# A change to a kernel

A Trainium2 kernel in raw Bass. Each change is traced through the code before it is run; then its result is given, and at the end why.

## The inputs

From the reference program:

~~~python
D_MODEL = 2048
BATCH = 1
SEQ = 256
DEPTH = 1
N_META = 16
D_MIX = D_MODEL
DA_HEADS = 8
DA_HEAD_DIM = 64
DA_WIDTH = DA_HEADS * 2 * DA_HEAD_DIM
GLA_HEADS = 4
GLA_WIDTH = D_MIX - DA_WIDTH
GLA_HEAD_V = GLA_WIDTH // GLA_HEADS
GLA_KEY_WIDTH = GLA_WIDTH // 2
GLA_HEAD_K = GLA_KEY_WIDTH // GLA_HEADS
GLA_GATE_RANK = 16
GLA_GATE_NORM = 16.0
GLA_CHUNK = 64
Q_BLOCK = 128
D_FF = 5632
CONV_W = 3
EPS = 1e-6
IN_SPLITS = (DA_WIDTH, DA_WIDTH, DA_WIDTH, GLA_KEY_WIDTH, GLA_KEY_WIDTH, GLA_WIDTH, GLA_WIDTH, GLA_GATE_RANK)
IN_COLS = sum(IN_SPLITS)
kernel_name = "hymba_diffattn_gla_convffn_trunk"
_drawn_inputs = setup_inputs
def setup_inputs(seed: int = 0) -> dict:
    key = jax.random.key(seed)
    ks = jax.random.split(key, 20)
    f32 = jnp.float32
    def nrm(k, shape, scale):
        return jax.random.normal(k, shape, f32) * scale
    def gain(k, shape):
        return 1.0 + 0.05 * jax.random.normal(k, shape, f32)
    return {
        "x": nrm(ks[0], (BATCH, SEQ, D_MODEL), 1.0),
        "meta_tokens": nrm(ks[1], (N_META, D_MODEL), 1.0),
        "pre_mix_g": gain(ks[2], (DEPTH, D_MODEL)),
        "w_in": nrm(ks[3], (DEPTH, D_MODEL, IN_COLS), D_MODEL ** -0.5),
        "da_lambda": nrm(ks[4], (DEPTH, 4, DA_HEAD_DIM), 0.1),
        "da_subln_g": gain(ks[5], (DEPTH, 2 * DA_HEAD_DIM)),
        "gla_gate_w2": nrm(ks[6], (DEPTH, GLA_GATE_RANK, GLA_KEY_WIDTH), GLA_GATE_RANK ** -0.5),
        "gla_gate_b": nrm(ks[7], (DEPTH, GLA_KEY_WIDTH), 0.01),
        "gla_norm_g": gain(ks[8], (DEPTH, GLA_HEAD_V)),
        "w_out": nrm(ks[9], (DEPTH, D_MIX, D_MODEL), D_MIX ** -0.5),
        "post_mix_g": gain(ks[10], (DEPTH, D_MODEL)),
        "pre_ffn_g": gain(ks[11], (DEPTH, D_MODEL)),
        "w_up": nrm(ks[12], (DEPTH, D_MODEL, 2 * D_FF), D_MODEL ** -0.5),
        "conv_w": nrm(ks[13], (DEPTH, CONV_W, 2 * D_FF), CONV_W ** -0.5),
        "conv_b": nrm(ks[14], (DEPTH, 2 * D_FF), 0.01),
        "w_down": nrm(ks[15], (DEPTH, D_FF, D_MODEL), D_FF ** -0.5),
        "post_ffn_g": gain(ks[16], (DEPTH, D_MODEL)),
    }
def setup_inputs(seed=0):
    import zlib
    import numpy as np
    out = dict(_drawn_inputs(seed))
    spreads = {}
    factors = {'da_lambda': 133.296, 'gla_gate_b': 26.087, 'conv_b': 7.014}
    for name, (base, spread) in spreads.items():
        noise = np.random.default_rng([zlib.crc32(name.encode()), seed]).standard_normal(out[name].shape)
        drawn = base * np.exp(spread * noise) if base else spread * noise
        out[name] = __import__('jax').numpy.asarray(drawn.astype(out[name].dtype))
    for name, factor in factors.items():
        out[name] = (out[name] * factor).astype(out[name].dtype)
    return out
~~~

## The kernel

This version passes the check below. Parts that the changes do not touch are left out, as marked.

~~~python
# ... lines 1 to 5 stand in the diff
ACT = mybir.ActivationFunctionType
AX = mybir.AxisListType
F32 = mybir.dt.float32
F32R = mybir.dt.float32r
BF16 = mybir.dt.bfloat16
P = 128
EPS = 1e-6
MASKED = -1e30
BIGGEST = 3e38
CHUNK = 1024
RAW = 8
SPLIT = 4
STREAM_LEAD = 4
SIDE = 4
BANK = 512
def lo_on_vector(j):
    return j % 2 == 0
# ... lines 23 to 34 left out
    for name, at in (("c_scores", C_SLOT), ("c_T", C_T_SLOT), ("c_attend", C_ATTEND_SLOT), ("c_sums", C_SUMS_SLOT)):
# ... lines 36 to 62 left out
def k_lag(hd):
    return 4 if hd < 3 else 3
def o_lag(hd):
# ... lines 66 to 71 stand in the diff
    n_tok = features.shape[2]
    n_meta = n_tok - seq
    KT = d_model // P
    CONV_TAPS = 3
    Q0 = n_meta - (CONV_TAPS - 1)
    NQ = n_tok - Q0
    d_ff = w_down.shape[1]
    dh = da_lambda.shape[2]
# ... lines 80 to 88 left out
    NM = n_meta - Q0
    NF = d_ff // P
# ... lines 91 to 101 left out
    T_Q, T_K, T_V = 0, n_da, 2 * n_da
    T_QG, T_KG, T_VG, T_GG = 24, 28, 32, 40
    N_PROJ = 48
    pairs = []
# ... lines 106 to 114 left out
    N_UP = d_ff // 256
    UP1 = OUT1 + 8 * N_UP
    DOWN1 = UP1 + 2 * (d_ff // P)
    assert IN1 % RAW == OUT1 % RAW == UP1 % RAW == DOWN1 % RAW == 0
    N_BEFORE_UP = 2 * len(pairs) + KT
    N_OUT = (OUT1 - IN1) // RAW
    first_turn, turns = {}, 0
    for slot in range(IN1):
        for step in side_steps(slot, n_da, n_gla):
# ... lines 124 to 129 stand in the diff
        def sem(name):
            return ctx.enter_context(nc.semaphore(name))
        psum = ctx.enter_context(nc.psum_tensor("psum", [P, 8, BANK], F32))
        raw = sb("raw", [P, RAW, CHUNK])
        w_hi = sb("w_hi", [P, SPLIT, CHUNK], F32R)
        w_lo = sb("w_lo", [P, SPLIT, CHUNK], F32R)
        A_ROW = 288
        a_hi_rows = sb("a_hi", [P, KT, A_ROW], F32R)
        a_lo_rows = sb("a_lo", [P, KT, A_ROW], F32R)
        a_hi, a_lo = a_hi_rows[:, :, 0:n_tok], a_lo_rows[:, :, 0:n_tok]
        d_hi, d_lo = (rows[:].rearrange("p k t -> p (k t)")[:, 0:4 * seq].rearrange("p (s t) -> p s t", s=4)
                      for rows in (a_hi_rows, a_lo_rows))
        xT = sb("xT", [P, KT, n_tok])
        proj = sb("proj", [P, N_PROJ * n_tok])
# ... lines 144 to 180 left out
        c_p_blocks = sb("c_p_blocks", [P, 2, 4, NM])
        row_block = sb("row_block", [P, 4])
        m_rstd = sb("m_rstd", [P, n_gla * NM])
# ... lines 184 to 189 stand in the diff
        def tile(t, n=1):
            return proj[:, t * n_tok:(t + n) * n_tok]
        used = [0]
        def carve(words):
            used[0] += words
            assert used[0] <= TEMP
            return temp[:, used[0] - words:used[0]]
        G_PRE, G_POST, G_FFN, G_GATEB, G_NORM, G_SUB = 0, KT, 2 * KT, 3 * KT, 3 * KT + 4, 3 * KT + 6
# ... lines 198 to 235 left out
        assert used[0] == TEMP >= 3 * d_model
# ... lines 237 to 239 left out
        nat_junk = tile(8, KT)[:, 0:8 * BANK]
        act = proj[:, 0:NF * seq]
        CV0 = NF * seq
        u_sb = proj[:, CV0:CV0 + 2 * NQ].rearrange("p (m t) -> p m t", m=2)
# ... lines 244 to 256 stand in the diff
            sem(n) for n in ("gain_landed", "par_landed", "lam_landed", "w2_landed",
                             "tail_landed", "g_row_landed"))
        raw_landed = [sem(f"raw_landed{j}") for j in range(RAW)]
        hi_ready = sem("hi_ready")
        lo_ready_v = sem("lo_ready_v")
        lo_ready_p = sem("lo_ready_p")
        chunk_used = sem("chunk_used")
        tiles_evacuated = sem("tiles_evacuated")
        side_full = [sem(f"side_full{b}") for b in range(SIDE)]
        side_free = [sem(f"side_free{b}") for b in range(SIDE)]
        consts_made, par_ready = sem("consts_made"), sem("par_ready")
# ... lines 268 to 282 left out
        a_hi_ready = sem("a_hi_ready")
        a_ready = sem("a_ready")
        y_squared = sem("y_squared")
        y_summed, y_half_made, eps_made = sem("y_summed"), sem("y_half_made"), sem("eps_made")
        y_sums_full, y_root_made, y_rstd_made, row_full = (
            sem(n) for n in ("y_sums_full", "y_root_made", "y_rstd_made", "row_full"))
        y_scaled, x1_ready = sem("y_scaled"), sem("x1_ready")
        nat_full, nat_free, nat_squared = sem("nat_full"), sem("nat_free"), sem("nat_squared")
        row_copied = sem("row_copied")
        halo_summed, halo_full, x1_ms_ready, x1_root_made, x1_rstd_made, x1_row_full = (
            sem(n) for n in ("halo_summed", "halo_full", "x1_ms_ready", "x1_root_made", "x1_rstd_made", "x1_row_full"))
# ... lines 294 to 299 stand in the diff
                             "f_done", "f_done_p", "stored"))
        XT_PARTS = ((0, 2), (2, 4), (4, 8), (8, 12), (12, 16))
        PART_OF = {k0: n for n, (k0, _) in enumerate(XT_PARTS)}
        def lo_ready(j):
            return lo_ready_v if lo_on_vector(j) else lo_ready_p
        def load_chunk(sp, src, rev, j, first_round=False):
            if not first_round:
                sp.wait_ge(lo_ready(j), rev * 4 + (j // 2 - 3))
            dst = raw[:, j, :]
            if len(src.shape) == 3:
                dst = dst.rearrange("p (k n) -> p k n", k=4)
            sp.dma_start(dst, src).then_inc(raw_landed[j], 16)
        def split_hi(eng, rev, j, first=False):
            eng.wait_ge(raw_landed[j], rev * 16 + 16)
            if not first:
                eng.wait_ge(chunk_used, rev * RAW + (j - SPLIT + 1))
            eng.activation(w_hi[:, j % SPLIT, :], raw[:, j, :], ACT.Copy).then_inc(hi_ready, 1)
        def split_lo(eng, rev, j):
            eng.wait_ge(hi_ready, rev * RAW + (j + 1))
            eng.tensor_tensor(w_lo[:, j % SPLIT, :], raw[:, j, :], w_hi[:, j % SPLIT, :], ALU.subtract)\
               .then_inc(lo_ready(j), 1)
        def await_split(pe, rev, j):
            pe.wait_ge(lo_ready(j), rev * 4 + (j // 2 + 1))
        def project_chunk(pe, rev, j, bank, t0, t1, await_tile=None, k0=None):
            await_split(pe, rev, j)
            for kk in range(4):
                k = (4 * (j % 4) if k0 is None else k0) + kk
                if await_tile:
                    await_tile(k)
                for m in range(2):
                    cols = slice(kk * 2 * P + m * P, kk * 2 * P + (m + 1) * P)
                    for step, (w, a) in enumerate(((w_hi, a_hi), (w_lo, a_hi), (w_hi, a_lo))):
# ... lines 332 to 337 stand in the diff
            return 4 + turn(step, n) % SIDE
        def await_free(pe, step, n=0):
            if turn(step, n) >= SIDE:
                pe.wait_ge(side_free[turn(step, n) % SIDE], turn(step, n) // SIDE)
        def await_full(eng, step, n=0):
            eng.wait_ge(side_full[turn(step, n) % SIDE], turn(step, n) // SIDE + 1)
        def await_evacuated(eng, step, n=0):
            eng.wait_ge(side_free[turn(step, n) % SIDE], turn(step, n) // SIDE + 1)
# ... lines 346 to 350 left out
        SUMS = 260
        def nat_bank(n):
            return ROW_BANK if n == 7 else NAT_BANK
        def chain(eng, s):
            count = [0]
            def link(ins):
                count[0] += 1
                ins.then_inc(s, 1)
                eng.wait_ge(s, count[0])
# ... lines 360 to 371 left out
        def _(sp):
# ... lines 373 to 380 left out
            for c in range(4, IN1):
                col = pairs[c // 4][0]
# ... lines 383 to 389 left out
                if c == 6:
# ... lines 391 to 393 left out
                    sp.dma_start(par[:, KT:], columns[:, KT:]).then_inc(par_landed, 16)
            with sp.Fori(0, (OUT1 - IN1) // RAW) as i:
                for j in range(RAW):
                    cols = bass.ds(i * 4 * P + 2 * P * (j // 4), 2 * P)
                    load_chunk(sp, w_out_v[:, 4 * (j % 4):4 * (j % 4) + 4, cols], i + IN1 // RAW, j)
            for j in range(RAW):
                cols = slice(d_ff * (j % 2), d_ff * (j % 2) + 2 * P)
                load_chunk(sp, w_up_v[:, 4 * (j // 2):4 * (j // 2) + 4, cols], OUT1 // RAW, j)
            with sp.Fori(1, N_UP) as i:
# ... lines 403 to 421 stand in the diff
            def masked(t, value, pattern, base, mult, op, fill):
                link(pool.memset(t, value))
                return pool.affine_select(out=t, in_=t, compare_op=op, fill=fill, base=base, pattern=pattern,
# ... lines 425 to 429 left out
            pool.memset(eps[:], EPS).then_inc(eps_made, 1)
# ... lines 431 to 467 left out
            pool.wait_ge(lo_ready_p, (IN1 + STREAM_LEAD) // 2)
            with pool.Fori(0, (OUT1 - IN1) // RAW) as i:
                for j in range(RAW):
                    if not lo_on_vector(j):
                        split_lo(pool, i + (IN1 + j + STREAM_LEAD) // RAW, (j + STREAM_LEAD) % RAW)
            with pool.Fori(0, N_UP) as i:
# ... lines 474 to 490 stand in the diff
            copy = lambda dst, src: act_e.activation(dst, src, ACT.Copy)
            act_e.dma_start(xT[:, 0:2, :], features[:, 0:2, :]).then_inc(xT_landed[0], 16)
            act_e.dma_start(par[:, 0:KT], columns[:, 0:KT]).then_inc(gain_landed, 16)
            act_e.wait_ge(consts_made, 2)
            link(act_e.activation(root_junk[:], ones[:, 0:3], ACT.Sqrt))
            act_e.wait_ge(gain_landed, 16)
            for k in range(KT):
                if k in PART_OF:
                    act_e.wait_ge(xT_landed[PART_OF[k]], 16)
                if k % 4 == 2 and k > 4:
                    act_e.wait_ge(hi_ready, k // 4)
# ... lines 502 to 666 left out
            def natural(n):
                act_e.wait_ge(nat_full, n + 1)
                src = psum[:, nat_bank(n), :]
# ... lines 670 to 674 left out
            def conv_current(i, half, c_sb_new=False):
                for m in range(2):
                    t = 2 * half + m
                    act_e.wait_ge(tiles_evacuated, i * 4 + (N_BEFORE_UP + t + 1))
                    if not c_sb_new:
                        act_e.wait_ge(act_made, i * 2)
                    act_e.activation(c_sb[:, t, :], u_sb[:, m, NM:NQ], ACT.Identity,
                                     scale=tap(2, i * 2 + (m + NF * half)), bias=tap(3, i * 2 + (m + NF * half)))\
# ... lines 683 to 687 left out
            def up_iteration(i, last=False):
                for half in range(2):
                    for j in range(4 * half, 4 * half + 4):
# ... lines 691 to 702 stand in the diff
                up_hi(k)
            split_ahead_up(0, 0)
            up_hi(6)
# ... lines 706 to 731 left out
            act_e.activation(x1_rstd[0:NM, 2:3], psum[0:NM, NAT_BANK, SUMS:SUMS + 1], ACT.Sqrt, scale=1.0 / d_model,
                             bias=eps[0:NM])
# ... lines 734 to 744 left out
            split_ahead_up(1, 6)
            split_ahead_up(1, 7)
            conv_current(1, 1)
# ... lines 748 to 786 stand in the diff
            link = chain(dve, dve_chain)
            def x_lo(k):
                dve.wait_ge(x_hi_ready, k + 1)
                dve.scalar_tensor_tensor(out=a_lo[:, k, :], in0=xT[:, k, :], scalar=par_col(G_PRE + k), in1=a_hi[:, k, :],
                                         op0=ALU.mult, op1=ALU.subtract).then_inc(x_lo_ready, 1)
            def first_half_hi(half):
                dve.wait_ge(raw_landed[0] if half else first_landed, 16)
                cols = slice(half * BANK, (half + 1) * BANK)
                dve.tensor_copy(w_hi[:, 0, cols], raw[:, 0, cols]).then_inc(hi_ready if half else first_hi, 1)
# ... lines 796 to 806 left out
            def evacuate_pair(p, used):
                _, t0, kind = pairs[p]
                a = Q0 if kind == "q" else 0
                dve.wait_ge(chunk_used, used)
                for m in range(2):
                    dst, src = tile(t0 + m)[:, a:n_tok], psum[:, 2 * (p % 2) + m, 0:n_tok - a]
# ... lines 813 to 1128 left out
            def evacuate_up(i, half, used, u_sb_new=False, bank=0):
# ... lines 1130 to 1136 left out
                for m in range(2):
                    t = 2 * half + m
                    w = i * 2 + (m + NF * half)
                    dve.wait_ge(tiles_evacuated, i * 4 + (N_BEFORE_UP + t + 1))
                    dve.wait_ge(tap_done, i * 4 + (t + 1))
                    dve.scalar_tensor_tensor(out=c_sb[:, t, :], in0=u_sb[:, m, 1:1 + seq], scalar=tap(1, w),
                                             in1=c_sb[:, t, :], op0=ALU.mult, op1=ALU.add).then_inc(conv_step, 1)
                    dve.wait_ge(conv_step, i * 4 + (t + 1))
                    dve.scalar_tensor_tensor(out=c_sb[:, t, :], in0=u_sb[:, m, 0:seq], scalar=tap(0, w),
                                             in1=c_sb[:, t, :], op0=ALU.mult, op1=ALU.add).then_inc(conv_done, 1)
            def gate_up(i):
                for m in range(2):
                    dve.wait_ge(silu_done, i * 2 + (m + 1))
# ... lines 1150 to 1168 stand in the diff
            dve.tensor_reduce(x1_rstd[:, 0:2], x1_ss[:], AX.X, ALU.add).then_inc(x1_ms_ready, 1)
            split_ahead_up(1, 0)
            dve.wait_ge(x1_root_made, 1)
# ... lines 1172 to 1179 left out
            gate_up(0)
            split_ahead_up(1, 4)
            evacuate_up(1, 0, 4, bank=Y2_BANK)
# ... lines 1183 to 1236 stand in the diff
                for col, src in sources:
                    rows, cols = src.shape
                    mm = pe.transpose(psum[0:cols, bank, col:col + rows], src, ident[0:rows, 0:rows])
                return mm
            def gla_transposes(bank, t):
                return transposes(bank, [(0, proj[:, t * n_tok - 64:t * n_tok + 64])] +
                                  [(n * P, tile(t)[:, TOKENS[n][0]:TOKENS[n][1]]) for n in (1, 2)])
            def busy(bank, n):
                for _ in range(n):
                    pe.matmul(psum[:, bank, 0:P], ones[:], ident[:], start=True, stop=True)
            def spread(bank, cols, rstd):
                rows = rstd.shape[0]
                last = cols.stop - cols.start
# ... lines 1250 to 1256 left out
            def lr(step):
                pe.wait_ge(tail_ready, 1)
                await_free(pe, step)
                for k in range(0, KT, 4):
                    for g in range(4):
                        mm = pe.matmul(psum[2 * rank * g:2 * rank * (g + 1), bank_of(step), 0:n_tok],
# ... lines 1263 to 1459 left out
            def product(bank, j, kk, m, k, ncol):
                cols = slice(kk * 2 * P + m * P, kk * 2 * P + (m + 1) * P)
                for step, (w, a) in enumerate(((w_hi, a_hi), (w_lo, a_hi), (w_hi, a_lo))):
                    mm = pe.matmul(psum[:, bank, 0:ncol], w[:, j % SPLIT, cols], a[:, k, 0:ncol],
                                   start=(k == 0 and step == 0), stop=(k == KT - 1 and step == 2))
                return mm
# ... lines 1466 to 1521 left out
            for j in range(RAW):
# ... lines 1523 to 1532 left out
                if j == 1:
                    pe.wait_ge(x1_rstd_made, 1)
                    spread(NAT_BANK, slice(0, NM), x1_rstd[0:NM, 2:3])
                    for t in range(2):
                        mm = spread(NAT_BANK, slice(NM + t * P, NM + (t + 1) * P), x1_rstd[:, t:t + 1])
                    mm.then_inc(x1_row_full, 1)
# ... lines 1539 to 1579 stand in the diff
    import numpy as np
    from concourse import bacc
    from concourse.bass_utils import run_bass_kernel_spmd
    given = {name: np.asarray(a) for name, a in inputs.items()}
    tokens = np.concatenate([given["meta_tokens"], given["x"][0]], axis=0)
    n_tok, d_model = tokens.shape
    w_in = given["w_in"]
    rank = given["gla_gate_w2"].shape[1]
# ... lines 1588 to 1607 left out
    for name, a in laid.items():
        a = np.ascontiguousarray(a)
        arrays[f"in_{name}"] = a
        args.append(nc.dram_tensor(f"in_{name}", a.shape, mybir.dt.from_np(a.dtype), kind="ExternalInput").ap())
    shape = tuple(given["x"].shape)
# ... lines 1613 to 1616 left out
~~~

## The check

Each version is built for the chip and then run in the instruction-level simulator with its race detector on. The run must end, and the outputs must be finite and agree with the reference within bounds. A version can fail by a data race, a semaphore race, a deadlock, NaN or inf, wrong values, a read of memory that it has not written, or a refusal by the build. The simulator fills memory that was never written with NaN and refuses most reads of bytes that still belong to an earlier tile. The race detector takes semaphore waits and drains, with what follows from them, as order. Queue order serves between TensorE's matmuls and transposes, except in the row-tile case below; on another engine it does not order a compute instruction's write after an earlier compute instruction's read, whatever the distance. It also counts as data races, when nothing orders them, two engines on one PSUM bank and 32-partition quadrant, reads included; two matmuls from different row tiles of one tiling mode into one bank and quadrant; and two Pool instructions in which different Q7 cores both read or both write the same 16 partitions, the cores being counted from each operand's start partition. A wait on an engine's compute instruction covers its earlier compute instructions. Most reads of SBUF or PSUM bytes last written under another tensor's name are refused, padding included.

## Change 1, to the kernel above

~~~diff
--- before.py
+++ after.py
@@ -1,5 +1,6 @@
 import math
 from contextlib import ExitStack
+from dataclasses import dataclass
 import concourse.bass as bass
 from concourse import mybir
 ALU = mybir.AluOpType
@@ -66,6 +67,37 @@
     return 8 if hd < 3 else 7
 def o_T_lag(hd):
     return 12 if hd < 3 else 10
+PASSES = ("ss" + "Sss" * 5 + "Sssss", "ss" + "SsSss" * 3 + "Sssss")
+SEVEN = ((0, 1, 2, 3, 4, 5), (2, 3, 4, 5, 0, 1, 6))
+FORM_AT = ({0: (0, 0), 1: (1, 1), 2: (2, 2), 3: (3, 3), 4: (4, 0), 5: (5, 1)},
+           {2: (2, 2), 3: (3, 3), 4: (4, 0), 5: (5, 1), 0: (6, 2), 1: (7, 3), 6: (8, 0)})
+KEPT = 4
+N_SUMS = 7
+@dataclass
+class Pair:
+    half: int
+    seven: bool
+    pair: int
+    unit: int
+    chunk: int
+    plain: int
+    seventh: int
+    form: int
+    at: int
+    place: int
+def down_pairs(n_pairs):
+    pairs, unit, plain, seventh = [], 0, 0, 0
+    for half, kinds in enumerate(PASSES):
+        assert len(kinds) == n_pairs
+        sevens, others = list(SEVEN[half]), [n for n in range(n_pairs) if n not in SEVEN[half]]
+        for place, kind in enumerate(kinds):
+            n = (sevens if kind == "S" else others).pop(0)
+            form, at = FORM_AT[half][n] if kind == "S" else (0, 0)
+            pairs.append(Pair(half, kind == "S", n, unit, 2 * len(pairs), plain, seventh, form, at, place))
+            unit += 4 if kind == "S" else 2
+            plain += 0 if kind == "S" else 2
+            seventh += 1 if kind == "S" else 0
+    return pairs
 def trunk(nc, features, columns, lr_columns, w_first, w_in, da_lambda, gate_rows, w_out, w_up, w_down, post_ffn_g,
           out):
     _, seq, d_model = out.shape
@@ -124,6 +156,8 @@
             first_turn[step] = turns
             turns += BANKS_OF[step[0]]
     Y2_BANK, ROW_BANK, NAT_BANK = 4, 6, 7
+    DOWN = down_pairs(NF // 2)
+    LAST_SEVEN = len(PASSES[0]) - 5
     with ExitStack() as ctx:
         def sb(name, shape, dt=F32):
             return ctx.enter_context(nc.sbuf_tensor(name, shape, dt))
@@ -184,6 +218,7 @@
         og_ss = sb("og_ss", [P, 2])
         f_ss = sb("f_ss", [P, 6])
         f_ms = sb("f_ms", [P, 2])
+        f_part = sb("f_part", [P, 1])
         tail_gained = sb("tail_gained", [P, KT, 2 * rank])
         TEMP = 6304
         temp = sb("temp", [P, TEMP])
@@ -244,13 +279,19 @@
         c_sb = proj[:, CV0 + 2 * NQ:CV0 + 2 * NQ + 4 * seq].rearrange("p (m t) -> p m t", m=4)
         x1_nat = temp[:, 0:2 * d_model].rearrange("p (t f) -> p t f", t=2)
         g_row = temp[:, 2 * d_model:3 * d_model]
-        y_out = proj[:, 0:2 * d_model]
         y = psum[:].rearrange("p b n -> p (b n)")
-        x1_flat = temp[:, 0:2 * d_model]
         def diagonals(bank):
             return y[:, bank * BANK + N_S - 2 * n_tok:bank * BANK + N_S].rearrange("p (q k) -> p q k", q=2)[:, :, n_tok - P:]
-        F_PIECES = [slice(n * BANK, m * BANK) for n, m in ((0, 2), (2, 4), (4, 5), (5, 6), (6, 7), (7, 8))]
-        f_junk = xT[:].rearrange("p k t -> p (k t)")
+        banks = lambda a, b: y[:, a * BANK:b * BANK]
+        F_BANK = (6, 4)
+        F_FIRST = (proj[:, CHUNK:2 * CHUNK], proj[:, 2 * CHUNK:3 * CHUNK])
+        F_SECOND = (proj[:, 3 * CHUNK:4 * CHUNK], proj[:, 0:CHUNK])
+        pair_act = proj[:, 0:N_SUMS * 4 * P].rearrange("p (n b t) -> p n b t", n=N_SUMS, b=4)
+        pair_sums = xT[:].rearrange("p k t -> p (k t)")[:, 0:N_SUMS * 4 * P].rearrange("p (n b t) -> p n b t", n=N_SUMS, b=4)
+        f_hi, f_lo = (rows[:].rearrange("p k t -> p (k t)")[:, 4 * seq:4 * seq + 4 * 7 * P]
+                      .rearrange("p (s f t) -> p s f t", s=4, f=7) for rows in (a_hi_rows, a_lo_rows))
+        w_diff = proj[:, CV0:CV0 + 3 * BANK]
+        rests = (F_FIRST, F_SECOND)
         first_landed = sem("first_landed")
         xT_landed = [sem(f"xT_landed{n}") for n in range(5)]
         gain_landed, par_landed, lam_landed, w2_landed, tail_landed, g_row_landed = (
@@ -294,6 +335,10 @@
         tap_done, conv_step, conv_done, silu_done, act_made = (
             sem(n) for n in ("tap_done", "conv_step", "conv_done", "silu_done", "act_made"))
         d_hi_ready, d_ready = sem("d_hi_ready"), sem("d_ready")
+        sum_step, sums_made, form_hi_ready, form_ready = (
+            sem(n) for n in ("sum_step", "sums_made", "form_hi_ready", "form_ready"))
+        diff_step, diffs_ready, d_w_ready = sem("diff_step"), sem("diffs_ready"), sem("d_w_ready")
+        one_copied, prep_step, f_added = sem("one_copied"), sem("prep_step"), sem("f_added")
         banks_done = sem("banks_done")
         f_ss_ready, f_ms_ready, f_rms_ready, f_recip, f_gained, f_scaled, f_done, f_done_p, stored = (
             sem(n) for n in ("f_ss_ready", "f_ms_ready", "f_rms_ready", "f_recip", "f_gained", "f_scaled",
@@ -332,6 +377,41 @@
                         mm = pe.matmul(psum[:, bank + m, 0:t1 - t0], w[:, j % SPLIT, cols], a[:, k, t0:t1],
                                        start=(k == 0 and step == 0), stop=(k == KT - 1 and step == 2))
             mm.then_inc(chunk_used, 1)
+        def chunk_rows(c):
+            pr = DOWN[c // 2]
+            odd = (c % 2 == 0) == pr.seven
+            return 2 * pr.pair + odd, pr.half
+        def unit_of(c):
+            return DOWN[c // 2].unit + c % 2
+        def raw_of(c):
+            return raw[:, c % RAW, :]
+        def await_landed(eng, c):
+            eng.wait_ge(raw_landed[c % RAW], 16 * ((UP1 + c) // RAW + 1))
+        def w_unit(w, u):
+            return w[:, u % SPLIT, :]
+        def unit_source(pr, n):
+            return raw_of(pr.chunk + n) if n < 2 else w_diff[:, 0:CHUNK] if n == 2 else w_diff[:, CHUNK:]
+        def out_bank(half, t, n):
+            return 4 * (1 - half) + 2 * t + n
+        def product_bank(half, n):
+            return 4 * half + n
+        def product(half, n):
+            return banks(product_bank(half, n), product_bank(half, n) + 1)
+        def unit_hi(eng, pr, n):
+            u = pr.unit + n
+            src = unit_source(pr, n)
+            eng.wait_ge(chunk_used, UP1 + u - SPLIT + 1)
+            if n < 2:
+                await_landed(eng, pr.chunk + n)
+            if pr.seven and n > 0:
+                eng.wait_ge(diffs_ready, 2 * pr.seventh + min(n, 2))
+            eng.activation(w_unit(w_hi, u)[:, 0:src.shape[1]], src, ACT.Copy).then_inc(hi_ready, 1)
+        def unit_lo(eng, pr, n):
+            u = pr.unit + n
+            src = unit_source(pr, n)
+            eng.wait_ge(hi_ready, UP1 + u + 1)
+            eng.tensor_tensor(w_unit(w_lo, u)[:, 0:src.shape[1]], src, w_unit(w_hi, u)[:, 0:src.shape[1]], ALU.subtract)\
+               .then_inc(d_w_ready, 1)
         def turn(step, n=0):
             return first_turn[step] + n
         def bank_of(step, n=0):
@@ -403,19 +483,26 @@
                 for j in range(RAW):
                     load_chunk(sp, w_up_v[:, 4 * (j % 4):4 * (j % 4) + 4, bass.ds(i * 2 * P + d_ff * (j // 4), 2 * P)],
                                i + OUT1 // RAW, j)
-            with sp.Fori(0, (DOWN1 - UP1) // RAW) as i:
-                for j in range(RAW):
-                    load_chunk(sp, w_down[0, bass.ds(i * 4 * P + j // 2 * P, P), (j % 2) * CHUNK:(j % 2 + 1) * CHUNK],
-                               i + UP1 // RAW, j)
-            for n, done, count in ((0, f_done, 1), (1, f_done_p, 1), (3, f_done, 2), (4, f_done, 3), (2, f_done_p, 2),
-                                   (5, f_done, 4)):
+            for c in range(2 * len(DOWN)):
+                kt, half = chunk_rows(c)
+                if c >= RAW:
+                    u = unit_of(c - RAW)
+                    if u < SPLIT:
+                        sp.wait_ge(lo_ready(u), UP1 // 2 + u // 2 + 1)
+                    else:
+                        sp.wait_ge(d_w_ready, u - SPLIT + 1)
+                else:
+                    sp.wait_ge(lo_ready(c), UP1 // RAW * 4 + (c // 2 - 3))
+                sp.dma_start(raw_of(c), w_down[0, kt * P:(kt + 1) * P, half * CHUNK:(half + 1) * CHUNK])\
+                    .then_inc(raw_landed[c % RAW], 16)
+            second = [F_SECOND[t] for t in range(2)]
+            for piece, t, feat, done, count in (
+                    (F_FIRST[0], 0, 0, f_done, 1), (second[0], 0, CHUNK, f_done_p, 1),
+                    (F_FIRST[1][:, BANK:], 1, BANK, f_done, 2), (second[1][:, 0:BANK], 1, CHUNK, f_done, 3),
+                    (F_FIRST[1][:, 0:BANK], 1, 0, f_done_p, 2), (second[1][:, BANK:], 1, CHUNK + BANK, f_done, 4)):
                 sp.wait_ge(done, count)
-                cols = F_PIECES[n]
-                t = cols.start // d_model
-                feats = slice(cols.start - t * d_model, cols.stop - t * d_model)
-                sp.dma_start(out[0, t * P:(t + 1) * P, feats], y_out[:, cols])\
-                    .then_inc(stored, 16)
-            sp.wait_ge(stored, 16 * len(F_PIECES))
+                sp.dma_start(out[0, t * P:(t + 1) * P, feat:feat + piece.shape[1]], piece).then_inc(stored, 16)
+            sp.wait_ge(stored, 16 * 6)
         @block.gpsimd
         def _(pool):
             link = chain(pool, pool_chain)
@@ -474,17 +561,9 @@
                 for j in range(RAW):
                     if not lo_on_vector(j):
                         split_lo(pool, i + (OUT1 + j + STREAM_LEAD) // RAW, (j + STREAM_LEAD) % RAW)
-            with pool.Fori(0, (DOWN1 - UP1) // RAW - 1) as i:
-                for j in range(RAW):
-                    if not lo_on_vector(j):
-                        split_lo(pool, i + (UP1 + j + STREAM_LEAD) // RAW, (j + STREAM_LEAD) % RAW)
-            for c in range(DOWN1 - RAW + STREAM_LEAD, DOWN1):
-                if not lo_on_vector(c):
-                    split_lo(pool, c // RAW, c % RAW)
-            for n in (1, 2):
-                pool.wait_ge(f_scaled, n)
-                cols = F_PIECES[n]
-                pool.tensor_tensor(y_out[:, cols], y_out[:, cols], x1_flat[:, cols], ALU.add).then_inc(f_done_p, 1)
+            for n, (piece, x1) in enumerate(((F_SECOND[0], x1_nat[:, 0, CHUNK:]), (F_FIRST[1][:, 0:BANK], x1_nat[:, 1, 0:BANK]))):
+                pool.wait_ge(f_scaled, n + 1)
+                pool.tensor_tensor(piece, piece, x1, ALU.add).then_inc(f_done_p, 1)
         @block.scalar
         def _(act_e):
             link = chain(act_e, act_chain)
@@ -691,12 +770,18 @@
                         split_ahead_up(i, j)
                         if last and j == 4:
                             act_e.wait_ge(chunk_used, UP1 - 3)
-                            for kt in range(2):
-                                down_hi(kt, kt)
+                            for n in range(2):
+                                down_hi(DOWN[0], n)
                     conv_current(i, half)
-            def down_hi(kt, slot):
+            def down_hi(pr, n):
+                kt = 2 * pr.pair + n
                 act_e.wait_ge(act_made, kt + 1)
-                copy(d_hi[:, slot, :], act[:, bass.ds(kt * seq, seq)]).then_inc(d_hi_ready, 1)
+                copy(d_hi[:, (pr.plain + n) % 4, :], act[:, kt * seq:(kt + 1) * seq]).then_inc(d_hi_ready, 1)
+            def form_hi(pr):
+                act_e.wait_ge(sums_made, 4)
+                for src, f in ((pair_act[:, pr.pair, 1:4, :], slice(0, 3)), (pair_sums[:, pr.pair], slice(3, 7))):
+                    ins = copy(f_hi[:, pr.at, f, :], src)
+                ins.then_inc(form_hi_ready, 1)
             up_hi(0)
             up_hi(1)
             for k in range(2, 6):
@@ -748,39 +833,43 @@
             with act_e.Fori(2, N_UP - 1) as i:
                 up_iteration(i)
             up_iteration(N_UP - 1, last=True)
-            with act_e.Fori(0, (DOWN1 - UP1) // RAW - 1) as i:
-                for j in range(RAW):
-                    split_hi(act_e, i + (UP1 + j + STREAM_LEAD) // RAW, (j + STREAM_LEAD) % RAW)
-                    if j % 2 == 0:
-                        down_hi(i * 4 + (j // 2 + 2), (j // 2 + 2) % 4)
-            for c in range(DOWN1 - RAW + STREAM_LEAD, DOWN1):
-                split_hi(act_e, c // RAW, c % RAW)
-                if c % 2 == 0:
-                    down_hi((c - UP1) // 2, (c - UP1) // 2 % 4)
-            def f_square(n):
-                act_e.activation(f_junk[:, F_PIECES[n]], y[:, F_PIECES[n]], ACT.Square, accum_out=f_ss[:, n:n + 1])\
-                    .then_inc(f_ss_ready, 1)
-            def f_sqrt(t):
-                act_e.wait_ge(f_ms_ready, t + 1)
-                act_e.activation(f_ms[:, t:t + 1], f_ms[:, t:t + 1], ACT.Sqrt).then_inc(f_rms_ready, 1)
-            act_e.wait_ge(banks_done, 2)
-            f_square(0)
-            act_e.wait_ge(banks_done, 4)
-            f_square(1)
-            f_sqrt(0)
-            act_e.wait_ge(banks_done, 5)
-            f_square(2)
+            def f_square(dst, src, n):
+                act_e.activation(dst, src, ACT.Square, accum_out=f_ss[:, n:n + 1]).then_inc(f_ss_ready, 1)
+            for pr in DOWN:
+                if pr.place == LAST_SEVEN + 2:
+                    act_e.wait_ge(chunk_used, UP1 + pr.unit - 2)
+                    copy(rests[pr.half][1][:, 0:BANK], product(pr.half, 0)).then_inc(one_copied, 1)
+                for n in range(4 if pr.seven else 2):
+                    if pr.unit + n >= SPLIT:
+                        unit_hi(act_e, pr, n)
+                    if not pr.seven and pr is not DOWN[0]:
+                        down_hi(pr, n)
+                    if pr.seven and n == 0 and (pr.half == 0 or pr.form > max(f for f, _ in FORM_AT[0].values())):
+                        form_hi(pr)
+                if pr.half == 1 and pr.place == 2:
+                    for t in range(2):
+                        act_e.wait_ge(f_added, t + 1)
+                        f_square(banks(out_bank(0, t, 0), out_bank(0, t, 0) + 2), F_FIRST[t], 3 * t)
+            f_bank = lambda t, n: banks(out_bank(1, t, n), out_bank(1, t, n) + 1)
+            for n in range(2):
+                act_e.wait_ge(f_added, 2 + n + 1)
+                f_square(F_SECOND[0][:, n * BANK:(n + 1) * BANK], f_bank(0, n), 1 + n)
+            act_e.wait_ge(f_ms_ready, 1)
+            act_e.activation(f_ms[:, 0:1], f_ms[:, 0:1], ACT.Sqrt).then_inc(f_rms_ready, 1)
+            act_e.wait_ge(f_added, 2 + 3)
+            f_square(F_SECOND[1][:, 0:BANK], f_bank(1, 0), 4)
             act_e.wait_ge(f_recip, 1)
-            act_e.wait_ge(f_gained, 2)
-            act_e.activation(y_out[:, CHUNK:2 * CHUNK], y_out[:, CHUNK:2 * CHUNK], ACT.Copy, scale=f_ms[:, 0:1])\
+            act_e.wait_ge(f_gained, 4)
+            act_e.activation(F_SECOND[0], banks(out_bank(1, 0, 0), out_bank(1, 0, 0) + 2), ACT.Copy, scale=f_ms[:, 0:1])\
                 .then_inc(f_scaled, 1)
-            for n in (3, 4, 5):
-                act_e.wait_ge(banks_done, n + 3)
-                f_square(n)
-            f_sqrt(1)
+            act_e.wait_ge(f_added, 2 + 4)
+            f_square(F_SECOND[1][:, BANK:], f_bank(1, 1), 5)
+            act_e.wait_ge(f_ss_ready, 6)
+            act_e.wait_ge(f_ms_ready, 2)
+            act_e.activation(f_ms[:, 1:2], f_ss[:, 5:6], ACT.Sqrt, scale=1.0 / d_model, bias=f_part[:])\
+                .then_inc(f_rms_ready, 1)
             act_e.wait_ge(f_recip, 2)
-            act_e.wait_ge(f_gained, 3)
-            act_e.activation(y_out[:, F_PIECES[2]], y_out[:, F_PIECES[2]], ACT.Copy, scale=f_ms[:, 1:2])\
+            act_e.activation(F_FIRST[1][:, 0:BANK], banks(F_BANK[1], F_BANK[1] + 1), ACT.Copy, scale=f_ms[:, 1:2])\
                 .then_inc(f_scaled, 1)
         @block.vector
         def _(dve):
@@ -1150,19 +1239,62 @@
                     dve.wait_ge(conv_done, i * 4 + (2 + m + 1))
                     dve.tensor_tensor(act[:, bass.ds(i * 2 * seq + m * seq, seq)], c_sb[:, m, :], c_sb[:, 2 + m, :],
                                       ALU.mult).then_inc(act_made, 1)
-            def up_iteration(i, last=False):
+            def pair_sum(n):
+                dve.wait_ge(act_made, 2 * N_SUMS)
+                if n in (1, 3):
+                    dve.wait_ge(sums_made, n if n == 1 else 3)
+                rows, sums = pair_act, pair_sums
+                a, b, op = ((rows[:, :, 0], rows[:, :, 2], ALU.add), (sums[:, :, 0], rows[:, :, 1], ALU.subtract),
+                            (rows[:, :, 1], rows[:, :, 0], ALU.subtract), (rows[:, :, 3], sums[:, :, 1], ALU.subtract))[n]
+                dve.tensor_tensor(sums[:, :, n], a, b, op).then_inc(sums_made, 1)
+            def up_iteration(i, last=False, sums=False):
                 for half in range(2):
                     for j in range(4 * half, 4 * half + 4):
                         split_ahead_up(i, j)
                         if last and j == 4:
-                            for kt in range(2):
-                                down_lo(kt, kt)
+                            for n in range(2):
+                                down_lo(DOWN[0], n)
+                        if sums and j % 2 == 1:
+                            pair_sum(j // 2)
                     evacuate_up(i, half, 4 * half + 4)
                 gate_up(i)
-            def down_lo(kt, slot):
-                dve.wait_ge(d_hi_ready, kt + 1)
-                dve.tensor_tensor(d_lo[:, slot, :], act[:, bass.ds(kt * seq, seq)], d_hi[:, slot, :],
+            def down_lo(pr, n):
+                kt, at = 2 * pr.pair + n, (pr.plain + n) % 4
+                dve.wait_ge(d_hi_ready, pr.plain + n + 1)
+                dve.tensor_tensor(d_lo[:, at, :], act[:, kt * seq:(kt + 1) * seq], d_hi[:, at, :],
                                   ALU.subtract).then_inc(d_ready, 1)
+            def form_lo(pr):
+                dve.wait_ge(form_hi_ready, pr.form + 1)
+                for src, f in ((pair_act[:, pr.pair, 1:4, :], slice(0, 3)), (pair_sums[:, pr.pair], slice(3, 7))):
+                    ins = dve.tensor_tensor(f_lo[:, pr.at, f, :], src, f_hi[:, pr.at, f, :], ALU.subtract)
+                ins.then_inc(form_ready, 1)
+            def differences(pr, part):
+                b2, b1 = raw_of(pr.chunk), raw_of(pr.chunk + 1)
+                if part == 0:
+                    for c in (pr.chunk, pr.chunk + 1):
+                        await_landed(dve, c)
+                    if pr.seventh > 0:
+                        dve.wait_ge(d_w_ready, max(o.unit for o in DOWN if o.seven and o.unit < pr.unit) + 4 - SPLIT)
+                    dve.tensor_tensor(w_diff[:, 0:BANK], b1[:, BANK:], b1[:, 0:BANK], ALU.subtract).then_inc(diff_step, 1)
+                    dve.wait_ge(diff_step, 2 * pr.seventh + 1)
+                    dve.tensor_tensor(b1[:, BANK:], b2[:, BANK:], b1[:, BANK:], ALU.subtract).then_inc(diffs_ready, 1)
+                else:
+                    dve.wait_ge(diff_step, 2 * pr.seventh + 1)
+                    dve.tensor_tensor(w_diff[:, BANK:CHUNK], b2[:, BANK:], w_diff[:, 0:BANK], ALU.subtract)\
+                        .then_inc(diff_step, 1)
+                    dve.wait_ge(diff_step, 2 * pr.seventh + 2)
+                    dve.tensor_tensor(w_diff[:, CHUNK:], b2[:, 0:BANK], w_diff[:, BANK:CHUNK], ALU.subtract)\
+                        .then_inc(diffs_ready, 1)
+            def prepare(pr):
+                five, six, seven = (product(pr.half, n) for n in (1, 2, 3))
+                (three, whole), (one, four) = ((r[:, 0:BANK], r[:, BANK:]) for r in rests[pr.half])
+                dve.wait_ge(one_copied, pr.half + 1)
+                dve.wait_ge(chunk_used, UP1 + pr.unit)
+                for n, (dst, a, b) in enumerate(((four, six, one), (three, seven, four), (four, five, four),
+                                                 (whole, five, three))):
+                    if n > 0:
+                        dve.wait_ge(prep_step, 4 * pr.half + n)
+                    dve.tensor_tensor(dst, a, b, ALU.add).then_inc(prep_step, 1)
             split_ahead_up(0, 4)
             split_ahead_up(0, 6)
             dve.wait_ge(nat_squared, 8)
@@ -1183,54 +1315,80 @@
             split_ahead_up(1, 6)
             evacuate_up(1, 1, 8, bank=ROW_BANK)
             gate_up(1)
-            with dve.Fori(2, N_UP - 1) as i:
+            with dve.Fori(2, N_UP // 2) as i:
+                up_iteration(i)
+            up_iteration(N_UP // 2, sums=True)
+            with dve.Fori(N_UP // 2 + 1, N_UP - 1) as i:
                 up_iteration(i)
             up_iteration(N_UP - 1, last=True)
             dve.wait_ge(act_made, 2 * N_UP)
-            with dve.Fori(0, (DOWN1 - UP1) // RAW - 1) as i:
-                for j in range(RAW):
-                    if lo_on_vector(j):
-                        split_lo(dve, i + (UP1 + j + STREAM_LEAD) // RAW, (j + STREAM_LEAD) % RAW)
-                    if j % 2 == 0:
-                        down_lo(i * 4 + (j // 2 + 2), (j // 2 + 2) % 4)
-            for c in range(DOWN1 - RAW + STREAM_LEAD, DOWN1):
-                if lo_on_vector(c):
-                    split_lo(dve, c // RAW, c % RAW)
-                if c % 2 == 0:
-                    down_lo((c - UP1) // 2, (c - UP1) // 2 % 4)
-            def f_gain(n):
-                dve.wait_ge(f_ss_ready, n + 1)
-                cols = F_PIECES[n]
-                gain = g_row[:, cols.start % d_model:(cols.stop - 1) % d_model + 1]
-                dve.tensor_tensor(y_out[:, cols], y[:, cols], gain, ALU.mult).then_inc(f_gained, 1)
-            def f_mean_square(t):
-                dve.wait_ge(f_ss_ready, 2 + 4 * t)
-                link(dve.tensor_reduce(f_ms[:, t:t + 1], f_ss[:, 2 * t:2 + 4 * t], AX.X, ALU.add))
-                dve.tensor_scalar(f_ms[:, t:t + 1], f_ms[:, t:t + 1], 1.0 / d_model, EPS, ALU.mult, ALU.add)\
-                    .then_inc(f_ms_ready, 1)
+            for p, pr in enumerate(DOWN):
+                following = DOWN[p + 1] if p + 1 < len(DOWN) else None
+                if pr.place == LAST_SEVEN + 2:
+                    prepare(DOWN[p - 1])
+                if pr.half == 1 and pr.place == 2:
+                    for t in range(2):
+                        if t == 0:
+                            dve.wait_ge(prep_step, 4)
+                            dve.wait_ge(banks_done, 2)
+                        else:
+                            dve.wait_ge(chunk_used, UP1 + DOWN[len(PASSES[0])].unit)
+                        src = banks(out_bank(0, t, 0), out_bank(0, t, 0) + 2)
+                        dve.tensor_tensor(F_FIRST[t], src, F_FIRST[t], ALU.add).then_inc(f_added, 1)
+                for n in range(4 if pr.seven else 2):
+                    if pr.unit + n >= SPLIT:
+                        unit_lo(dve, pr, n)
+                    if following and following.seven and not pr.seven:
+                        differences(following, n)
+                    if not pr.seven and pr is not DOWN[0]:
+                        down_lo(pr, n)
+                    if pr.seven and n == 0 and (pr.half == 0 or pr.form > max(f for f, _ in FORM_AT[0].values())):
+                        form_lo(pr)
+            def f_gain(dst, src, feat, n):
+                dve.wait_ge(f_ss_ready, n)
+                dve.tensor_tensor(dst, src, g_row[:, feat:feat + src.shape[1]], ALU.mult).then_inc(f_gained, 1)
+            def f_mean_square(ms, a, b, n):
+                dve.wait_ge(f_ss_ready, n)
+                link(dve.tensor_reduce(ms, f_ss[:, a:b], AX.X, ALU.add))
+                dve.tensor_scalar(ms, ms, 1.0 / d_model, EPS, ALU.mult, ALU.add).then_inc(f_ms_ready, 1)
             def f_reciprocal(t):
                 dve.wait_ge(f_rms_ready, t + 1)
                 dve.reciprocal(f_ms[:, t:t + 1], f_ms[:, t:t + 1]).then_inc(f_recip, 1)
-            def f_final(n, t):
+            def f_final(dst, src, x1, t, gained):
                 dve.wait_ge(f_recip, t + 1)
-                dve.wait_ge(f_gained, n + 1)
-                cols = F_PIECES[n]
-                dve.scalar_tensor_tensor(out=y_out[:, cols], in0=y_out[:, cols], scalar=f_ms[:, t:t + 1],
-                                         in1=x1_flat[:, cols], op0=ALU.mult, op1=ALU.add).then_inc(f_done, 1)
+                dve.wait_ge(f_gained, gained)
+                dve.scalar_tensor_tensor(out=dst, in0=src, scalar=f_ms[:, t:t + 1], in1=x1, op0=ALU.mult, op1=ALU.add)\
+                    .then_inc(f_done, 1)
+            f_bank = lambda t, n: banks(out_bank(1, t, n), out_bank(1, t, n) + 1)
+            def f_add(t, col):
+                dve.wait_ge(banks_done, 3 + 2 * t + col + 1)
+                dve.tensor_tensor(f_bank(t, col), f_bank(t, col), F_SECOND[t][:, col * BANK:(col + 1) * BANK], ALU.add)                    .then_inc(f_added, 1)
             dve.wait_ge(g_row_landed, 16)
-            f_gain(0)
-            f_mean_square(0)
-            f_gain(1)
+            dve.wait_ge(prep_step, 8)
+            for t in range(2):
+                f_gain(banks(F_BANK[t], F_BANK[t] + 2), F_FIRST[t], 0, 2)
+            f_add(0, 0)
+            f_gain(f_bank(0, 0), f_bank(0, 0), CHUNK, 3)
+            f_add(0, 1)
+            f_mean_square(f_ms[:, 0:1], 0, 3, 4)
+            f_gain(f_bank(0, 1), f_bank(0, 1), CHUNK + BANK, 4)
             f_reciprocal(0)
-            f_gain(2)
-            f_final(0, 0)
-            f_gain(3)
-            f_gain(4)
-            f_mean_square(1)
-            f_gain(5)
+            f_final(F_FIRST[0], banks(F_BANK[0], F_BANK[0] + 2), x1_nat[:, 0, 0:CHUNK], 0, 1)
+            gained = [banks(F_BANK[0] + n, F_BANK[0] + n + 1) for n in range(2)]
+            for n in range(2):
+                dve.wait_ge(f_done, 1)
+                f_add(1, n)
+                dve.wait_ge(f_added, 2 + 2 + n + 1)
+                f_gain(gained[n], f_bank(1, n), CHUNK + n * BANK, 4)
+                if n == 0:
+                    f_mean_square(f_part[:], 3, 5, 5)
             f_reciprocal(1)
-            for n in (3, 4, 5):
-                f_final(n, 1)
+            f_final(F_FIRST[1][:, BANK:], banks(F_BANK[1] + 1, F_BANK[1] + 2), x1_nat[:, 1, BANK:CHUNK], 1, 2)
+            for n in range(2):
+                if n == 1:
+                    dve.wait_ge(f_ss_ready, 6)
+                f_final(F_SECOND[1][:, n * BANK:(n + 1) * BANK], gained[n],
+                        x1_nat[:, 1, CHUNK + n * BANK:CHUNK + (n + 1) * BANK], 1, 5 + n)
         @block.tensor
         def _(pe):
             def transposes(bank, sources):
@@ -1539,41 +1697,80 @@
             with pe.Fori(2, N_UP) as i:
                 for j in range(RAW):
                     up_chunk(i, j)
-            def down_chunk(i, j, first=False):
-                await_split(pe, i + UP1 // RAW, j)
-                pe.wait_ge(d_ready, i * 4 + (j // 2 + 1))
+            def await_unit(u):
+                if u < SPLIT:
+                    await_split(pe, UP1 // RAW, u)
+                else:
+                    pe.wait_ge(d_w_ready, u - SPLIT + 1)
+            def plain(pr, n, t, col, first=False, last=False):
+                acts = [d[:, (pr.plain + n) % 4, t * P:(t + 1) * P] for d in (d_hi, d_lo)]
+                cols = slice(col * BANK, (col + 1) * BANK)
+                for k, (a, w) in enumerate(((acts[0], w_hi), (acts[1], w_hi), (acts[0], w_lo))):
+                    mm = pe.matmul(psum[:, out_bank(pr.half, t, col), :], a, w_unit(w, pr.unit + n)[:, cols],
+                                   start=(first and k == 0), stop=(last and k == 2))
+                return mm
+            def plain_chunk(pr, n, done=None):
+                await_unit(pr.unit + n)
+                pe.wait_ge(d_ready, pr.plain + n + 1)
                 for t in range(2):
+                    for col in range(2):
+                        mm = plain(pr, n, t, col, first=(pr.place == 0 and n == 0),
+                                   last=bool(done))
+                        if done and (t, col) != (1, 1):
+                            mm.then_inc(done, 1)
+                mm.then_inc(chunk_used, 1)
+            def seven_products(pr):
+                first, last = pr.place == PASSES[pr.half].index("S"), pr.place == LAST_SEVEN
+                one, five, six, seven = (product_bank(pr.half, n) for n in range(4))
+                out = lambda t, n: out_bank(pr.half, t, n)
+                pe.wait_ge(form_ready, pr.form + 1)
+                for n, products in enumerate((
+                        ((2, out(1, 0), 0), (6, out(1, 1), 1)), ((0, one, 0), (5, seven, 1)),
+                        ((3, five, 0), (4, six, 1)), ((1, out(0, 0), 0),))):
+                    await_unit(pr.unit + n)
+                    for form, bank, col in products:
+                        own = first and bank // 4 == pr.half
+                        for k, (a, w) in enumerate(((f_hi, w_hi), (f_lo, w_hi), (f_hi, w_lo))):
+                            mm = pe.matmul(psum[:, bank, :], a[:, pr.at, form, :],
+                                           w_unit(w, pr.unit + n)[:, col * BANK:(col + 1) * BANK],
+                                           start=(own and k == 0), stop=(last and bank // 4 == pr.half and k == 2))
+                    mm.then_inc(chunk_used, 1)
+            def final_banks(pr, last):
+                pe.wait_ge(d_ready, last.plain + 2)
+                for col in range(2):
                     for n in range(2):
-                        bank = 4 * t + 2 * (j % 2) + n
-                        for s, (a, w) in enumerate(((d_hi, w_hi), (d_lo, w_hi), (d_hi, w_lo))):
-                            mm = pe.matmul(psum[:, bank, :], a[:, j // 2, t * P:(t + 1) * P],
-                                           w[:, j % SPLIT, n * BANK:(n + 1) * BANK],
-                                           start=(first and s == 0), stop=False)
-                mm.then_inc(chunk_used, 1)
+                        await_unit(pr.unit + n)
+                        plain(pr, n, 0, col)
+                for n in range(2):
+                    await_unit(last.unit + n)
+                    for col in range(2):
+                        mm = plain(last, n, 0, col, last=(n == 1))
+                        if n == 1:
+                            mm.then_inc(banks_done, 1)
+                for col in range(2):
+                    for n in range(2):
+                        plain(pr, n, 1, col)
+                    for n in range(2):
+                        mm = plain(last, n, 1, col, last=(n == 1))
+                    mm.then_inc(banks_done, 1)
             pe.wait_ge(tiles_evacuated, N_BEFORE_UP + 2 * NF - 2)
             for b in range(SIDE):
                 pe.wait_ge(side_free[b], (turns - b + SIDE - 1) // SIDE)
-            for j in range(RAW):
-                if j == 1:
-                    pe.wait_ge(tiles_evacuated, N_BEFORE_UP + 2 * NF)
-                down_chunk(0, j, first=(j < 2))
-            N_DOWN = (DOWN1 - UP1) // RAW
-            with pe.Fori(1, N_DOWN - 1) as i:
-                for j in range(RAW):
-                    down_chunk(i, j)
-            for j in range(4):
-                down_chunk(N_DOWN - 1, j)
-            pe.wait_ge(d_ready, NF)
-            for bank in range(8):
-                t, h, n = bank // 4, bank // 2 % 2, bank % 2
-                for kt in range(2):
-                    j = 4 + 2 * kt + h
-                    if t == 0 and n == 0:
-                        await_split(pe, DOWN1 // RAW - 1, j)
-                    for s, (a, w) in enumerate(((d_hi, w_hi), (d_lo, w_hi), (d_hi, w_lo))):
-                        mm = pe.matmul(psum[:, bank, :], a[:, j // 2, t * P:(t + 1) * P],
-                                       w[:, j % SPLIT, n * BANK:(n + 1) * BANK], start=False, stop=(kt == 1 and s == 2))
-                mm.then_inc(banks_done, 1)
+            for p, pr in enumerate(DOWN):
+                if pr.place == 0 and pr.half == 1:
+                    pe.wait_ge(prep_step, 4)
+                if pr.place == 2:
+                    if pr.half == 0:
+                        pe.wait_ge(tiles_evacuated, N_BEFORE_UP + 2 * NF)
+                    else:
+                        pe.wait_ge(f_ss_ready, 2)
+                if pr.seven:
+                    seven_products(pr)
+                elif pr.half == 1 and pr.place == LAST_SEVEN + 3:
+                    final_banks(pr, DOWN[p + 1])
+                elif pr.half == 0 or pr.place < LAST_SEVEN + 4:
+                    for n in range(2):
+                        plain_chunk(pr, n, banks_done if n == 1 and pr.place == LAST_SEVEN + 4 else None)
 def as_columns(a):
     return a.reshape(-1, P).T
 def kernel(**inputs):
~~~

### Trace

1. The diff, hunk by hunk.
 - Header: `PASSES`, `SEVEN`, `FORM_AT`, `down_pairs` give a static schedule of seven-product pairs and plain pairs. `KEPT` has no use in the shown lines.
 - Buffers: `f_part`; `F_FIRST`/`F_SECOND`, `pair_act`, `w_diff` in `proj`; `pair_sums` in `xT`; `f_hi`/`f_lo` in `a_hi`/`a_lo`.
 - New semaphores `sum_step`, `sums_made`, `form_*`, `diff*`, `d_w_ready`, `one_copied`, `prep_step`, `f_added`.
 - Helpers for units and PSUM banks.
 - SP: loads follow units; six output stores.
 - Pool: down splits dropped, two final adds kept.
 - Scalar: `unit_hi`, `form_hi`, `f_square` and scalings.
 - Vector: `pair_sum`, `differences`, `prepare`, `form_lo`, a new tail.
 - Tensor: `plain_chunk`, `seven_products`, `final_banks`.

2. Schedule sizes. d_ff 5632 gives NF 44, so 22 pairs. "ss"+15+5 is 22 characters in both passes, with 6 and 7 S. Units: 6*4+16*2 = 56, then 7*4+15*2 = 58, 114 in all. `LAST_SEVEN` is 17, the S of the closing "Sssss" in both. The asserts hold.

3. Extents. `d_hi` takes 1024 words, `f_hi` 4*7*128 = 3584; the sum 4608 equals 16*288. `pair_sums` takes 3584 of the 4352 words of `xT`. `w_diff` takes 1536 of the 1540 words of `u_sb` plus `c_sb`. All fit, and the only new allocation is 4 bytes per partition.

4. Is the algebra right? Blocks b0..b3 are (even,t0), (even,t1), (odd,t0), (odd,t1). Sums are b0+b2, that minus b1, b1-b0, and b3 minus the second: Winograd's S1..S4 with the token rows swapped. Chunk order for a seven is odd row, then even row. `differences` makes T1 = B12-B11, T3 = B22-B12 in place, T2 = B22-T1 and B21-T2. Products go to t1 col 0 (b3·B21), t1 col 1 (S4·B22), t0 col 0 (b2·(B21-T2)), and four product banks. `prepare` forms U2, U3, U4 and U7 and puts them at [t0 col0 | t0 col1] and [one | t1 col1]. The signs agree, and each add has one PSUM input, `one` having been copied to SBUF; the Trainium skill's PSUM page says a second PSUM input would read as zeros.

5. Can `form_hi` overwrite `a_hi` while the up matmuls read it? Its first call follows `unit_hi` of unit 4, which waits `chunk_used >= UP1+1`; every up chunk is done. Slot 0 is reused at form 4, long after pair 0's units are counted. In half 1, pairs 2..5 reuse slots 2, 3, 0, 1; forms 6, 7, 8 are made anew. `F_FIRST` covers pairs 2..5, whose acts are no longer needed; `F_SECOND` covers pairs 6, 7, 0, 1, all consumed by place 17. That closes.

6. Streaming. SP load c >= 8 waits for the lo split of `unit_of(c-8)`: `d_w_ready >= u-3`, or `lo_ready` for u < 4. The differences reading that slot precede this split on Vector, so the wait covers them. `w_diff` is rewritten after `d_w_ready >= prev.unit`, exactly unit 3 of the previous seven. `unit_lo` sees differences through `hi_ready`, whose Scalar instruction waited `diffs_ready`. For "sSsS", Scalar at u waits unit u-4, whose forms were issued earlier, so no cycle appears.

7. PSUM in the two halves. Half 0: outputs 4..7, products 0..3; half 1 swaps. Half 1 place 0 waits `prep_step >= 4`, so the product banks have been read. Place 2 waits `f_ss_ready >= 2`, so Scalar's square dumps into banks 4..7 are finished. `start` falls once per bank in each half. `banks_done` reaches 3 in half 0, then 4..7 in `final_banks`; the waits `3+2*t+col+1` match.

8. The tail for token 0. `f_add(0,0)` writes bank 0 and brings `f_added` to 3; Scalar squares bank 0 as its third `f_ss_ready`; Vector's `f_gain(f_bank(0, 0), ..., 3)` waits for it. Bank 1 uses 4 likewise. Two engines never meet there.

9. The tail for token 1. Scalar has `act_e.wait_ge(f_added, 2 + 3)` then `f_square(F_SECOND[1][:, 0:BANK], f_bank(1, 0), 4)`: it reads bank `out_bank(1,1,0)` = 0+2+0 = 2, and is the fifth `f_ss_ready`. Vector, with n = 0, runs `f_add(1, 0)`, which brings `f_added` to 5, waits `f_added >= 5`, then `f_gain(gained[n], f_bank(1, n), CHUNK + n * BANK, 4)`. That gain reads bank 2 too, into bank 6. Does its wait, `f_ss_ready >= 4`, put it after the square? Four was reached by token 0's bank 1, so the fifth is not required. Does the square wait for the gain? It waits only for `f_added` 5, which precedes the gain; `f_gained` appears on Scalar after the square, and with 4. Neither order exists.

10. What that overlap is. Both engines start from the same increment and stream 512 columns of bank 2 on all four quadrants. The Trainium skill's PSUM page reports that a ScalarE read with a VectorE read on one bank and quadrant raises the collision, with wrong data; the check counts reads as well. For n = 1 the same holds on bank 3: the gain waits 4, while the square is the sixth increment. The later `f_mean_square(f_part[:], 3, 5, 5)` orders only the first square, and it comes after the first gain.

11. Remaining tail. `f_part` already carries 1/d_model and EPS, so Sqrt with scale on `f_ss[5]` and that bias is the right sum. `f_ms_ready` 2 precedes it. The last `f_final` waits `f_ss_ready >= 6` before writing over `F_SECOND[1]`'s second half, and for the first half `f_recip` 2 implies Scalar finished. The store counts 1, 2, 3, 4 and 1, 2 match producers. Nothing hangs.

12. Weighing. Schedule, algebra, slots and semaphore counts all close. The unordered reads of PSUM banks 2 and 3 by Scalar's squares and Vector's gains stand open; they are released together, so the overlap does not depend on a rare schedule. The forecast is a data race reported as a PSUM bank conflict in the closing normalisation.

Verdict before the run: it fails with a data race (chance of passing: 6 in 100).

### Result

The version failed with a data race.

~~~text
PsumBankConflict: PSUM bank conflict (core 0): DVE READ(psum) and the earlier Activation READ(psum) both use PSUM bank 2, partitions 0-31, and nothing orders them: the earlier instruction is Activation instruction #893 and engine DVE is only synchronized with Activation instructions through #892.
Prior Instruction I-2420 : ACT Activation wait:S[f_added]>=5 out=[dt.float32@proj_set:[[13056, 128], [1, 512]], dt.float32@f_ss_set+4:[[6, 128], [1, 1]]] in=[dt.float32@psum_set+1024:[[4096, 128], [1, 512]], 0, 1, 0] func=ActivationFunctionType.Square  update:S[f_ss_ready]++1
Current Instruction I-4418 : DVE TensorTensor wait:S[f_ss_ready]>=4 out=[dt.float32@psum_set+3072:[[4096, 128], [1, 512]]] in=[dt.float32@psum_set+1024:[[4096, 128], [1, 512]], dt.float32@temp_set+5120:[[6304, 128], [1, 512]]] op=AluOpType.mult  update:S[f_gained]++1
~~~

## Trying a fix

Step 9 found this fault. The Activation `Square` on bank 2 makes the fifth `f_ss_ready`, while the DVE gain waits only for `S[f_ss_ready]>=4`, hence synchronized through #892, not #893. Step 10 names the twin on bank 3, which needs six. The repair is to supply counts 5 and 6.

~~~diff
--- before.py
+++ after.py
@@ -1380,5 +1380,5 @@
                 f_add(1, n)
                 dve.wait_ge(f_added, 2 + 2 + n + 1)
-                f_gain(gained[n], f_bank(1, n), CHUNK + n * BANK, 4)
+                f_gain(gained[n], f_bank(1, n), CHUNK + n * BANK, 5 + n)
                 if n == 0:
                     f_mean_square(f_part[:], 3, 5, 5)
~~~

Each gain of token 1 now starts after the square of its own bank. No cycle arises: the squares wait for `f_added` 5 and 6, issued before the respective gains, and the second also for `f_recip` 1 and `f_gained` 4, both reached before these gains. Counts of increments are unchanged. The remaining tail closes on recount; the main risk is a separate fault in the closing stores or the output values, hidden by this early stop. Chance of passing: 88 in 100.

The patched version passed the check.

The pass confirms that the patched order is accepted and ends with right values; it was not run on a chip. The patch cures the fault on bank 2 and gives up the overlap of token 1's squares and gains. No run tested bank 3 alone. "hence synchronized through #892" is not exact: `S[f_ss_ready]>=4` covers the fourth square, and the `Sqrt` after it is covered by `f_reciprocal(0)` waiting for `f_rms_ready` 1.

## Why change 1 failed

The rule is the check's: two engines on one PSUM bank and quadrant need an order, reads included. Before the change, `f_gain(n)` waited for `f_ss_ready` at `n + 1`, the increment of that piece's own square, so each gain followed the other engine's read.

A chip would be harmed where the reads overlap: the Trainium skill's PSUM page measured ScalarE reads against VectorE reads on one bank and quadrant as a collision error with mostly wrong data.

The trace in hindsight. The forecast before the run was right, by the right cause. Step 9 decided it for bank 2, which the message settles. Step 10 named the same gap on bank 3; the failing run stopped before showing it, and the patched version closes it with the same expression. Recounted: 56 and 58 units, 4608 words of `a_hi`, 1540 words behind `w_diff`, `banks_done` 3 then 7. The sevens' algebra and the slot reuse in steps 4 to 7 also stand in the patched version, which passed. The deciding steps 9 and 10 rested on no left-out lines; step 5's "every up chunk is done" did, since the body of `up_chunk`, which must raise `chunk_used`, is left out.

To carry over. Where one semaphore increment releases two engines that both read one PSUM bank and quadrant, check that the later reader waits for a count that covers that very reader's instruction, not for an earlier count of the same semaphore.
